# A change to a kernel

A Trainium2 kernel in raw Bass. Each change is traced through the code before it is run; then its result is given, and at the end why.

## The inputs

From the reference program:

~~~python
D_MODEL = 1024
BATCH = 1
SEQ = 512
DEPTH = 2
MEM_LEN = 256
EPS = 1e-6
ROPE_THETA = 500000.0
Q_BLOCK = 128
DIFF_HEADS = 8
DIFF_HEAD_DIM = 64
DIFF_V_DIM = 2 * DIFF_HEAD_DIM
DIFF_ROT_DIM = DIFF_HEAD_DIM // 4
DIFF_QK_WIDTH = DIFF_HEADS * 2 * DIFF_HEAD_DIM
DIFF_V_WIDTH = DIFF_HEADS * DIFF_V_DIM
DIFF_LAMBDA_STD = 0.1
MLA_HEADS = 8
MLA_Q_LORA = 512
MLA_KV_LORA = 256
MLA_NOPE_DIM = 64
MLA_ROPE_DIM = 32
MLA_V_DIM = 64
MLA_QK_DIM = MLA_NOPE_DIM + MLA_ROPE_DIM
MLA_V_WIDTH = MLA_HEADS * MLA_V_DIM
CROSS_HEADS = 4
CROSS_HEAD_DIM = 128
CROSS_WIDTH = CROSS_HEADS * CROSS_HEAD_DIM
N_BRANCHES = 3
FFN_HIDDEN = -(-8 * D_MODEL // (3 * 256)) * 256
IN_SIZES = (DIFF_QK_WIDTH, DIFF_QK_WIDTH, DIFF_V_WIDTH, MLA_Q_LORA, MLA_KV_LORA, MLA_ROPE_DIM, CROSS_WIDTH, N_BRANCHES * D_MODEL)
IN_COLS = sum(IN_SIZES)
IN_SPLIT_POINTS = tuple(sum(IN_SIZES[:j + 1]) for j in range(len(IN_SIZES) - 1))
kernel_name = "hybrid_diffattn_mla_memxattn_gated_trunk"
def setup_inputs(seed: int = 0) -> dict:
    key = jax.random.key(seed)
    ks = iter(jax.random.split(key, 32))
    def w(shape):
        return jax.random.normal(next(ks), shape, jnp.float32) * (shape[-2] ** -0.5)
    def gain(shape):
        return 1.0 + 0.02 * jax.random.normal(next(ks), shape, jnp.float32)
    x = jax.random.normal(next(ks), (BATCH, SEQ, D_MODEL), jnp.float32)
    mem = jax.random.normal(next(ks), (BATCH, MEM_LEN, D_MODEL), jnp.float32)
    offsets = jax.random.randint(next(ks), (BATCH, 1), 0, 1024, dtype=jnp.int32)
    positions = offsets + jnp.arange(SEQ, dtype=jnp.int32)[None, :]
    return {
        "x": x,
        "mem": mem,
        "positions": positions,
        "attn_norm_w": gain((DEPTH, D_MODEL)),
        "w_in": w((DEPTH, D_MODEL, IN_COLS)),
        "diff_lambda": DIFF_LAMBDA_STD * jax.random.normal(next(ks), (DEPTH, 4, DIFF_HEAD_DIM), jnp.float32),
        "diff_subln_w": gain((DEPTH, DIFF_V_DIM)),
        "w_o_diff": w((DEPTH, DIFF_V_WIDTH, D_MODEL)),
        "mla_q_norm_w": gain((DEPTH, MLA_Q_LORA)),
        "mla_w_uq": w((DEPTH, MLA_Q_LORA, MLA_HEADS * MLA_QK_DIM)),
        "mla_kv_norm_w": gain((DEPTH, MLA_KV_LORA)),
        "mla_w_ukv": w((DEPTH, MLA_KV_LORA, MLA_HEADS * (MLA_NOPE_DIM + MLA_V_DIM))),
        "w_o_mla": w((DEPTH, MLA_V_WIDTH, D_MODEL)),
        "mem_norm_w": gain((DEPTH, D_MODEL)),
        "w_mem_kv": w((DEPTH, D_MODEL, 2 * CROSS_WIDTH)),
        "w_o_cross": w((DEPTH, CROSS_WIDTH, D_MODEL)),
        "w_out": w((DEPTH, D_MODEL, D_MODEL)),
        "ffn_norm_w": gain((DEPTH, D_MODEL)),
        "w_gate_up": w((DEPTH, D_MODEL, 2 * FFN_HIDDEN)),
        "w_down": w((DEPTH, FFN_HIDDEN, D_MODEL)),
        "final_norm_w": gain((D_MODEL,)),
    }
def setup_inputs(seed=0):
    import zlib
    import numpy as np
    out = dict(_drawn_inputs(seed))
    spreads = {}
    factors = {'attn_norm_w': 2.793,
     'diff_subln_w': 4.478,
     'mla_q_norm_w': 8.0,
     'mla_kv_norm_w': 8.0,
     'mem_norm_w': 8.0,
     'ffn_norm_w': 2.901,
     'final_norm_w': 2.949}
    for name, (base, spread) in spreads.items():
        noise = np.random.default_rng([zlib.crc32(name.encode()), seed]).standard_normal(out[name].shape)
        drawn = base * np.exp(spread * noise) if base else spread * noise
        out[name] = __import__('jax').numpy.asarray(drawn.astype(out[name].dtype))
    for name, factor in factors.items():
        out[name] = (out[name] * factor).astype(out[name].dtype)
    return out
~~~

## The kernel

This version passes the check below. Parts that the changes do not touch are left out, as marked.

~~~python
import math
from contextlib import ExitStack
import numpy as np
import concourse.bass as bass
from concourse import mybir
F32 = mybir.dt.float32
F32R = mybir.dt.float32r
BF16 = mybir.dt.bfloat16
I32 = mybir.dt.int32
ACT = mybir.ActivationFunctionType
ALU = mybir.AluOpType
AX = mybir.AxisListType
P = 128
D = 1024
SEQ = 512
MEM = 256
# ... lines 17 to 19 left out
KD = D // P
NT = SEQ // P
# ... lines 22 to 30 left out
HALF = SEQ // 2
# ... lines 32 to 34 left out
CROSS_SCALE = 128 ** -0.5
C_CKV, C_XQ = 3584, 3872
T_DQ, T_DK, T_DV, T_CQ, T_XQ, T_GATE = 0, 8, 16, 24, 28, 32
MASKED = -3.0e38
LN_EXP = "natural_log_exp_and_others"
# ... lines 40 to 46 stand in the diff
CAUSAL = NT * (NT + 1) // 2 * P
G_ATTN, G_FFN, G_MEM, G_Q, G_KV, G_SUB, G_LAM, G_N = 0, 8, 16, 24, 28, 30, 31, 32
GAIN_COLS = DEPTH * G_N + KD
def q_off(t):
    return P * t * (t + 1) // 2
def k_off(j):
    return P * (NT * j - j * (j - 1) // 2)
class Tally:
    def __init__(self, sem, by, before=1, **stages):
        self.sem, self.by, self.start, total = sem, by, {}, 0
# ... lines 57 to 59 left out
        self.total, self.before = total, before
    def at(self, layer, stage, step=0, k=0):
        base, per = self.start[stage]
        return layer * self.total + step * per + (self.before + base + k)
# ... lines 64 to 68 left out
def build_trunk(nc, x, mem, x_rows, positions, w_in, w_ckv, diff_lambda, w_o_diff, mla_w_uq, mla_w_ukv, w_o_mla, w_mem_kv,
                w_o_cross, w_out, w_gate_up, w_down, gain_cols, out, table_scratch, x_scratch, gate_scratch, rstd_scratch, v_scratch, c_scratch):
    ctx = ExitStack()
    with ctx:
        def sem(name):
            return ctx.enter_context(nc.semaphore(name))
# ... lines 75 to 83 left out
        xT = here("xT", [P, KD, SEQ])
# ... lines 85 to 91 left out
        h_hi = here("h_hi", [P, KD, SEQ], F32R)
        h_lo = here("h_lo", [P, KD, SEQ], F32R)
        raw = [here(f"raw{s}", [P, KD * P]) for s in range(2)]
        w_hi = [here(f"w_hi{s}", [P, KD * P], F32R) for s in range(4)]
        w_lo = [here(f"w_lo{s}", [P, KD * P], F32R) for s in range(4)]
# ... lines 97 to 113 left out
        gains = here("gains", [P, P])
# ... lines 115 to 124 left out
        def at(name, offset, shape, dt=F32):
            return nc.alloc_sbuf_tensor_at(name, shape, dt, offset=base + offset)
# ... lines 127 to 130 left out
        mem_hi = at("mem_hi", 0, [P, KD, MEM], F32R)
# ... lines 132 to 136 left out
        memT = at("memT", 88 * KB, [P, KD, MEM])
# ... lines 138 to 141 left out
        T = 56 * KB
# ... lines 143 to 180 left out
        gate_n_raw = at("gate_n_raw", T + 5 * KB, [P, 2, SEQ])
# ... lines 182 to 185 left out
        x_ss, x_root, x_work = (at(n, 43 * KB + 64 * i, [P, NT]) for i, n in enumerate(("x_ss", "x_root", "x_work")))
# ... lines 187 to 194 left out
        x_row = at("x_row", 64 * KB, [P, NT, D])
        mem_square = at("mem_square", 24 * KB, [P, KD, MEM])
        y_out = nc.alloc_sbuf_tensor_at("y_out", [P, NT, D], F32, offset=h_at)
        proj = [bank("proj0"), bank("proj1")]
        score = [bank("score0"), bank("score1"), bank("score2")]
# ... lines 200 to 204 left out
        raw_full = [sem("raw_full0"), sem("raw_full1")]
        SLOTS = dict(N=(6, 1), C=(4, CROSS - 1), A=(5, 1), Z=(9, 1), B=(5, HEADS - 1), L=(5, 1), E=(8, 2), F=(4, 2), G=(4, FT // 2), H=(8, 4))
        slot_hi = Tally(sem("slot_hi"), "act", **SLOTS)
        assert sum(per * steps for per, steps in SLOTS.values()) % 4 == 0
        slot_lo = Tally(sem("slot_lo"), "pool", 2, **SLOTS)
        slot_done = Tally(sem("slot_done"), "pe", **SLOTS)
# ... lines 211 to 243 left out
        GATE = dict(N=(2, 1), A=(2, 1), Z=(1, 1), B=(2, HEADS - 1), L=(5, 1))
        gate_copied = Tally(sem("gate_copied"), "act", **GATE)
# ... lines 246 to 272 left out
        kv_ready = Tally(sem("kv_ready"), "ve", Z=(NT, 1))
# ... lines 274 to 284 left out
        gl_ready = Tally(sem("gl_ready"), "ve", N1=(1, 1))
        mem_loaded = Tally(sem("mem_loaded"), "act", H=(32, 1))
        memh_hi = Tally(sem("memh_hi"), "act", N1=(KD, 1))
        memh_lo = Tally(sem("memh_lo"), "ve", N1=(KD, 1))
# ... lines 289 to 293 left out
        oc_used = Tally(sem("oc_used"), "ve", E=(4, 2))
# ... lines 295 to 300 left out
        gate_used = Tally(sem("gate_used"), "ve", **HID)
        hid_ready = Tally(sem("hid_ready"), "ve", **HID)
        hid_split_hi = Tally(sem("hid_split_hi"), "act", **HID)
        hid_split = Tally(sem("hid_split"), "ve", **HID)
# ... lines 305 to 311 stand in the diff
        x_squared, x_rooted, x_root_ready, mem_squared, mem_added, mem_summed, mem_rooted, mem_sum_full, mem_rstd_done = (
            sem(n) for n in ("x_squared", "x_rooted", "x_root_ready", "mem_squared", "mem_added", "mem_summed", "mem_rooted", "mem_sum_full", "mem_rstd_done"))
        n_sum_high, n_sum_split = sem("n_sum_high"), sem("n_sum_split")
        half_done, half_added, half_squared, half_summed = (sem(n) for n in ("half_done", "half_added", "half_squared", "half_summed"))
        y_ready, y_flipped, y_copied, y_rstd, stored = (sem(n) for n in ("y_ready", "y_flipped", "y_copied", "y_rstd", "stored"))
        y_scaled = [sem("y_scaled0"), sem("y_scaled1")]
        vec_step = Tally(sem("vec_step"), "ve", N1=(4, 1), C=(2, CROSS), A=(1, 1), P=(14, 1), B=(13, HEADS - 1), L=(7, 1),
                         E=(4, 2), N2=(4, 1), G=(2, FT // 2))
        tallies = [
            sq_done, sq_added, sum_high, sum_split, slot_hi, slot_done, tile_done, uq_copied, k_nope_copied, mv_high, mv_split, mq_copied, low_copied, om_done, score_full, bias_ready,
            exp_done, prob_ready, flip_full, flip_hi, flip_read, att_full, att_read, kv_copied,
            mla_ready, diff_ready, qk_hi, qk_split, x_stored, x_loaded, mem_loaded, xq_copied, v_copied, v_flipped, v_stored, v_loaded, v_high, v_split, c_flipped, c_stored, c_loaded, c_high, c_split, gate_copied, *gate_stored, gate_n_stored,
# ... lines 324 to 329 left out
        def ring(stage, s, e=0):
            first, per = slot_done.start[stage]
            return (first + e * per + s) % 4
        def of_head(n, k):
            return ("Z", 0, (8, 0, 7)[k]) if n == 0 else ("B", n - 1, (0, 1, 3)[k])
        V, Q, K = range(3)
        def flip_of(h, k):
            return flip[k % 2]
        def half_of(h):
            return slice(64 * (h % 2), 64 * (h % 2) + 64)
        def rope_of(h):
            return slice(ROPE_M * (h % 4), ROPE_M * (h % 4) + ROPE_M)
        def start_counts(engine, by, started=()):
            for t in tallies:
                if t.by == by and t not in started:
                    engine.sem_inc(t.sem, 1)
# ... lines 346 to 357 stand in the diff
                half = ring(stage, s, step if stage == "B" else 0) % 2
                for col, src in parts:
                    sp.dma_start(raw[half][:, col:col + src.shape[1]], src).then_inc(raw_full[half], 16)
            def tiles(w, l, k0, k1, tile, width=P):
                v = w[l:l + 1, bass.ds(tile, 1), :, k0 * width:k1 * width]
                return v.rearrange("a t p c -> (a t p) c")
            def whole(w, l, tile):
                return (0, tiles(w, l, 0, 4, tile)), (4 * P, tiles(w, l, 4, 8, tile))
            def cross_slots(l, i):
                slot(l, "C", i, 0, *whole(w_in, l, i + (T_XQ + 1)))
                slot(l, "C", i, 1, *whole(w_mem_kv, l, i + 1))
                slot(l, "C", i, 2, *whole(w_mem_kv, l, i + (CROSS + 1)))
# ... lines 370 to 372 left out
            def wide(l, half):
                return (0, tiles(mla_w_ukv, l, 0, 1, half, 512)), (512, tiles(mla_w_ukv, l, 1, 2, half, 512))
            def gate(l, i):
                return whole(w_in, l, T_GATE + i)
            def store_values(l, h):
                sp.wait_ge(v_flipped.sem, v_flipped.at(l, "B", h, 1))
                sp.wait_ge(v_loaded.sem, v_loaded.at(l, "B", h))
                sp.dma_start(v_scratch[h % 2, :, :], v_turned[:, :]).then_inc(v_stored.sem, 16)
            def load_values(l, h):
                sp.wait_ge(v_stored.sem, v_stored.at(l, "B", h, 16))
                sp.wait_ge(v_split.sem, v_split.at(l, "B", h - 1))
                blocks = v_scratch[h % 2, :, :].rearrange("(a j) (t b i) -> b j t a i", a=4, t=NT, b=4)
                for b in range(4):
# ... lines 386 to 396 stand in the diff
                    load_x_row(0)
                    load_x_row(1)
# ... lines 399 to 406 stand in the diff
                for i in range(2):
                    slot(l, "A", 0, i, *gate(l, GATES_A + i))
                for s, (k, n) in enumerate(KV_ROWS):
                    slot(l, "A", 0, 2 + s, (0, tiles(w_ckv, l, k, k + n - 1, 0, KV_LORA + ROPE_M)),
                         ((n - 1) * (KV_LORA + ROPE_M), tiles(w_ckv, l, k + n - 1, k + n, 0, KV_LORA + ROPE_M)))
                slot(l, "Z", 0, 0, *whole(w_in, l, T_DQ))
                slot(l, "Z", 0, 1, *two_tiles(l, 4))
                slot(l, "Z", 0, 2, *two_tiles(l, 0))
                slot(l, "Z", 0, 3, *two_tiles(l, 2))
                slot(l, "Z", 0, 4, *gate(l, GATES_Z))
                slot(l, "Z", 0, 5, *wide(l, 0))
                slot(l, "Z", 0, 6, *wide(l, 1))
# ... lines 419 to 443 left out
                        slot(l, "E", jj, 2 * e, (0, tiles(w_o_mla, l, 0, 4, j)), (4 * P, tiles(w_o_cross, l, 0, 4, j)))
# ... lines 445 to 459 left out
            for n, t in enumerate((0, 2)):
                sp.wait_ge(y_scaled[0], n + 1)
                sp.dma_start(out[0, t * P:(t + 1) * P, :], y_out[:, t, :]).then_inc(stored, 16)
            sp.wait_ge(stored, 16 * NT)
        @block.gpsimd
        def _(pool):
# ... lines 466 to 471 left out
            for b in range(2):
                g.memset(pool_mark[:, b:b + 1], 0.0).then_inc(slot_lo.sem, 1)
# ... lines 474 to 487 left out
            g.memset(eps[:, :], EPS)
            step(g.memset(mask[:, :, :], 0.0))
            for half in range(2):
                step(g.affine_select(out=mask[:, half, :], in_=mask[:, half, :], compare_op=ALU.is_ge, fill=MASKED,
# ... lines 492 to 506 stand in the diff
                    pool.wait_ge(slot_hi.sem, r * 4 + (slot_hi.before + s + 5))
                    low(s)
        @block.tensor
        def _(pe):
            mm = nc.tensor.matmul
            start_counts(pe, "pe")
            def product(pieces):
                last = len(pieces) - 1
                for n, (o, sh, sl, mh, ml) in enumerate(pieces):
                    mm(o, sh, mh, start=n == 0, stop=False)
                    mm(o, sh, ml, start=False, stop=False)
                    ins = mm(o, sl, mh, start=False, stop=n == last)
                return ins
            def unit(l, stage, step, s, b, free, n, rhs, width=P, cols=SEQ, first=0, before=None, start=True, stop=True, w=None):
                pe.wait_ge(slot_lo.sem, slot_lo.at(l, stage, step, s + 1))
# ... lines 522 to 536 left out
            def unit_high_first(l, stage, step, s, b, free, rhs, cols=SEQ, before=None, between=None):
                pe.wait_ge(slot_hi.sem, slot_hi.at(l, stage, step, s + 1))
                pe.wait_ge(free[0].sem, free[1])
                w = ring(stage, s)
                o = (proj[b] if isinstance(b, int) else b)[:, 0:cols]
                for k in range(KD):
                    if before:
                        before(k)
                    rh, rl = rhs(k)
                    mm(o, w_hi[w][:, k * P:(k + 1) * P], rh, start=k == 0, stop=False)
                    mm(o, w_hi[w][:, k * P:(k + 1) * P], rl, start=False, stop=False)
                if between:
                    between()
                pe.wait_ge(slot_lo.sem, slot_lo.at(l, stage, step, s + 1))
                for k in range(KD):
                    ins = mm(o, w_lo[w][:, k * P:(k + 1) * P], rhs(k)[0], start=False, stop=k == KD - 1)
                return ins
            def h_rhs(k):
# ... lines 555 to 563 left out
            def causal_scores(l, h, n):
                pe.wait_ge(exp_done.sem, exp_done.at(l, "B", h, 4 * n))
                for b, group in enumerate(((3,), (2, 0), (1,))):
                    for t in group:
                        o = score[b][:, 384 * (t == 0):384 * (t == 0) + (t + 1) * P]
                        cols = slice(t * P, (t + 1) * P)
# ... lines 570 to 595 left out
            def latent_attend(l, h):
                pe.wait_ge(flip_read.sem, flip_read.at(l, "B", h, 3))
                pe.wait_ge(att_read.sem, att_read.at(l, "B", h))
                for j in range(NT):
                    cols = slice(k_off(j), k_off(j) + SEQ - j * P)
# ... lines 601 to 617 left out
            def latent_keys(l, banks):
# ... lines 619 to 621 left out
                for s, (k0, n) in enumerate(KV_ROWS):
                    w = ring("A", 2 + s)
                    pe.wait_ge(slot_lo.sem, slot_lo.at(l, "A", 0, 3 + s))
                    for t, b in enumerate(banks):
                        c = slice(t * P, (t + 1) * P)
                        for k in range(n):
                            o, m, first = b[:, 0:width], slice(k * width, (k + 1) * width), k0 + k == 0
# ... lines 629 to 656 left out
            def head(l, h):
# ... lines 658 to 660 left out
                unit(l, "B", h, 0, 0, (gate_copied, gate_copied.at(l, "B", h)) if h else (diff_ready, diff_ready.at(l, "B", 0, 2)),
                     KD, h_rhs, w=w(0)).then_inc(slot_done.sem, 1)
# ... lines 663 to 668 left out
                unit(l, "B", h, 1, 1, (ssq_read, ssq_read.at(l, "B", h)) if h else (v_copied, v_copied.at(l, "B", 0, 1)),
                     KD, h_rhs, w=w(1)).then_inc(slot_done.sem, 1)
# ... lines 671 to 681 left out
            def last_head(l, h):
                def gate(i, b, free):
                    unit(l, "L", 0, i, b, free, KD, h_rhs).then_inc(slot_done.sem, 1)
# ... lines 685 to 703 left out
                pe.wait_ge(slot_lo.sem, slot_lo.at(l, "E", jj, 2 * e + 1))
                pe.wait_ge(om_used.sem, om_used.at(l, "E", jj, e))
                pe.wait_ge(oc_used.sem, oc_used.at(l, "E", jj, e))
# ... lines 707 to 745 left out
            def project_xq(l, i):
                unit(l, "C", i, 0, 0, (kv_copied, kv_copied.at(l, "C", i + 1)), KD, h_rhs).then_inc(slot_done.sem, 1)
            def mem_rhs(k):
                return mem_hi[:, k, :], mem_lo[:, k, :]
            def project_mem(l, stage, step, s, b, free):
                unit(l, stage, step, s, b, free, KD, mem_rhs, cols=MEM).then_inc(slot_done.sem, 1)
            def project_cq(l, i):
                unit(l, "C", i, 3, 1, (kv_copied, kv_copied.at(l, "C", i + 1, 1)), KD, h_rhs).then_inc(slot_done.sem, 1)
# ... lines 754 to 762 left out
            def spread_x():
                pe.wait_ge(x_root_ready, 1)
                pe.wait_ge(ssq_read.sem, ssq_read.at(0, "N1"))
                for t in range(NT):
                    ins = mm(ssq[:, t * P:(t + 1) * P], x_root[:, t:t + 1].to_broadcast([P, P]), ident[:, :], start=True, stop=True)
                ins.then_inc(ssq_full.sem, 1)
            def spread_memory():
                pe.wait_ge(mem_rooted, 1)
                for t in range(NM):
                    ins = mm(att[:, t * P:(t + 1) * P], mem_root[:, t:t + 1].to_broadcast([P, P]), ident[:, :], start=True, stop=True)
# ... lines 773 to 804 stand in the diff
                    pe.wait_ge(pair_lo.sem, pair_lo.at(l, "A", 0, k + 1 - KD))
                unit(l, "N", 0, 0, 0, (kv_copied, kv_copied.at(l, "C")), KD, h_rhs, before=tile_split).then_inc(slot_done.sem, 1)
                unit(l, "N", 0, 1, score[1], (oc_used, oc_used.at(l, "E")), KD, h_rhs).then_inc(slot_done.sem, 1)
                pe.wait_ge(n_sum_split, 1)
                pe.wait_ge(ssq_read.sem, ssq_read.at(l, "N1"))
                mm(ssq[:, :], ones_r[:, :], q_sum_hi[:, :], start=True, stop=False)
                mm(ssq[:, :], ones_r[:, :], q_sum_lo[:, :], start=False, stop=True).then_inc(ssq_full.sem, 1)
                unit(l, "N", 0, 2, 1, (tile_ready, tile_ready.at(l, "C")), KD, h_rhs).then_inc(slot_done.sem, 1)
            def new_layer(l):
# ... lines 814 to 817 left out
                unit_high_first(l, "N", 0, 3, flip[0], (flip_read, flip_read.at(l, "N")), h_rhs).then_inc(slot_done.sem, 1)
                unit_high_first(l, "N", 0, 4, score[1], (gate_copied, gate_copied.at(l, "N", 0, 1)), mem_rhs, cols=MEM,
                                between=None if l else spread_x, before=lambda k: pe.wait_ge(memh_lo.sem, memh_lo.at(l, "N1", 0, k + 1))).then_inc(slot_done.sem, 1)
# ... lines 821 to 824 left out
            for l in range(DEPTH):
                new_layer(l)
                for i in range(CROSS - 1):
                    cross_scores(l, i)
                    if i == 0:
                        pe.wait_ge(gate_copied.sem, gate_copied.at(l, "N", 0, 2))
# ... lines 831 to 839 left out
                unit(l, "A", 0, 0, 0, (kv_copied, kv_copied.at(l, "C", CROSS)), KD, h_rhs).then_inc(slot_done.sem, 1)
# ... lines 841 to 864 left out
                for jj in range(2):
                    for e in range(4):
# ... lines 867 to 871 left out
                                pe.wait_ge(outs_split.sem, outs_split.at(l, "E", 0, SPLIT.index(k) + 1))
                        if e:
                            both(l, jj, e)
                        else:
                            unit(l, "E", jj, 2 * e, score[0], (om_used, om_used.at(l, "E", jj, e)), 4,
                                 lambda k: (outs_hi[:, 8 + k, :], outs_lo[:, 8 + k, :]), before=lambda k: split(8 + k)).then_inc(om_done.sem, 1)
                            unit(l, "E", jj, 2 * e, score[1], (oc_used, oc_used.at(l, "E", jj, e)), 4,
                                 lambda k: (outs_hi[:, 12 + k, :], outs_lo[:, 12 + k, :]), first=4 * P,
                                 before=lambda k: split(12 + k)).then_inc(slot_done.sem, 1)
# ... lines 881 to 889 left out
                                pe.wait_ge(mix_split.sem, mix_split.at(l, "E", 0, k + 1))
                        unit(l, "F", jj, e, e % 2, (tile_ready, tile_ready.at(l, "F", jj, e - 1)), KD,
                             lambda k: (mix_hi[:, k, :], mix_lo[:, k, :]), before=mixed).then_inc(slot_done.sem, 1)
                unit(l, "G", 0, 0, 0, (tile_ready, tile_ready.at(l, "F", 1, 3)), KD, h_rhs,
                     before=lambda k: pe.wait_ge(pair_lo.sem, pair_lo.at(l, "F", 0, k + 1))).then_inc(slot_done.sem, 1)
# ... lines 895 to 928 left out
            def last_down(half, c, n, k):
                w, o, cols = ring("H", 4 + c), proj[1 - half][:, 0:HALF], slice(half * HALF, (half + 1) * HALF)
# ... lines 931 to 957 left out
            for half in range(2):
                for c, n in enumerate(DOWN):
# ... lines 960 to 964 left out
                        sum_half(0)
            flip_half(1)
            sum_half(1)
        @block.scalar
# ... lines 969 to 974 stand in the diff
            def copy(out, in_):
                return sc.activation(out, in_, ACT.Copy)
            def split_ahead(l, stage, step, s, e=0):
                n = slot_hi.index(l, stage, step, s)
                act.wait_ge(slot_done.sem, slot_done.at(l, stage, step, s))
                q = s + AHEAD
                w = ring(stage, q, e)
                act.wait_ge(raw_full[w % 2], n * 16 + (AHEAD * 16 + (16 if w % 2 else 32)))
                copy(w_hi[w][:, :], raw[w % 2][:, :]).then_inc(slot_hi.sem, 1)
            def copy_gate(l, stage, step, s, b, k):
# ... lines 985 to 987 left out
                copy(gate_out[k % 2][:, :], proj[b][:, :]).then_inc(gate_copied.sem, 1)
            def store_gate(l, stage, step, k, i, first=0):
                act.wait_ge(gate_copied.sem, gate_copied.at(l, stage, step, k - first + 1))
                act.dma_start(gate_scratch[bass.ds(i, 1), :, :].rearrange("a p n -> (a p) n"), gate_out[k % 2][:, :]).then_inc(gate_stored[k % 2].sem, 16)
            def load_gates(l, jj, e):
                for g in range(3):
                    act.dma_start(gate_in[:, 3 * (e % 2) + g, :],
                                  gate_scratch[bass.ds(jj * 4 + (e + g * KD), 1), :, :].rearrange("a p n -> (a p) n")).then_inc(gate_loaded[e % 2].sem, 16)
# ... lines 996 to 1006 left out
            def flip_high(l, stage, step, k, dst, src):
                act.wait_ge(flip_full.sem, flip_full.at(l, stage, step, k + 1))
                copy(dst, src).then_inc(flip_hi.sem, 1)
# ... lines 1010 to 1146 left out
                act.wait_ge(gate_n_stored.sem, gate_n_stored.at(l, "N", 0, 32))
# ... lines 1148 to 1192 left out
            def memory_high(l, i):
                act.wait_ge(att_full.sem, att_full.at(l, "C", i))
                act.wait_ge(c_loaded.sem, c_loaded.at(l, "C", i))
                copy(v_hi[:, 0:NM, :], c_rows[:, :, :]).then_inc(c_high.sem, 1)
            def first_slot(s):
# ... lines 1198 to 1219 stand in the diff
                act.wait_ge(slot_done.sem, slot_done.at(l, "N", 0, 2 + 2 * i))
                copy(gate_n_raw[:, i, :], (score[1], flip[0])[i][:, :]).then_inc(gate_copied.sem, 1)
                store_early_gate(l, i)
            def store_early_gate(l, i):
                act.wait_ge(gate_copied.sem, gate_copied.at(l, "N", 0, i + 1))
                act.dma_start(gate_scratch[GATES_N + i, :, :], gate_n_raw[:, i, :]).then_inc(gate_n_stored.sem, 16)
# ... lines 1226 to 1230 left out
            def row_squares(rows, landed, sums, squared, t0, t1):
                for t in range(t0, t1):
                    act.wait_ge(landed[t], 16)
                    sc.activation(rows[:, t, :], rows[:, t, :], ACT.Square, scale=float(D) ** -0.5, accum_out=sums[:, t:t + 1]).then_inc(squared, 1)
            def memory_squares(k0, k1):
                for k in range(k0, k1):
                    sc.activation(mem_square[:, k, :], memT[:, k, :], ACT.Square, scale=float(D) ** -0.5).then_inc(mem_squared, 1)
# ... lines 1238 to 1255 stand in the diff
                    store_early_gate(l, 1)
                else:
                    act.wait_ge(tile_ready.sem, tile_ready.at(l, "C"))
                    act.dma_start(x_scratch[:, 6:8, :], xT[:, 6:8, :]).then_inc(x_stored.sem, 16)
                    act.wait_ge(sq_added.sem, sq_added.at(l, "C"))
                    copy(q_sum_hi[:, :], x_sum[:, :]).then_inc(n_sum_high, 1)
                    act.wait_ge(mem_loaded.sem, mem_loaded.at(l, "H"))
                    memory_tiles(l)
                    keep_gate(l, 0)
                    split_ahead(l, "N", 0, 1)
                    rms(l, "N1", 0, 0, r=rstd_x)
# ... lines 1267 to 1270 left out
                act.wait_ge(rstd_done.sem, rstd_done.at(l, "N1", 0, 1))
                if l == 0:
                    act.sem_inc(ssq_read.sem, 1)
                    act.sem_inc(rms_ready.sem, 1)
# ... lines 1275 to 1289 left out
            def later_cross(l, i, tile, first=False):
                if l:
                    tiles = bass.ds(2 * i, 2)
# ... lines 1293 to 1321 left out
                    act.wait_ge(x_stored.sem, x_stored.at(0, "N1", 0, 64))
# ... lines 1323 to 1325 left out
                act.wait_ge(rstd_stored.sem, rstd_stored.at(l, "N", 0, 16))
# ... lines 1327 to 1387 left out
                            act.wait_ge(gate_scaled.sem, gate_scaled.at(l, "E", jj, 3 * e + g + 1))
# ... lines 1389 to 1393 left out
                        act.wait_ge(mix_ready.sem, mix_ready.at(l, "E", jj, e + 1))
# ... lines 1395 to 1453 left out
            for half in range(2):
                cols, pair_t, t = slice(half * HALF, (half + 1) * HALF), slice(2 * half, 2 * half + 2), 2 * half + 1
# ... lines 1456 to 1467 left out
        def _(ve):
# ... lines 1469 to 1573 left out
            def out_qk(l, h, which, b, last=None):
                stage, step, s = of_head(h, which)
                ve.wait_ge(slot_done.sem, slot_done.at(l, stage, step, s + 1))
                last = last or (qk_split, qk_split.at(l, "B", h, 1 if which == K else 0))
# ... lines 1578 to 1586 left out
            def norm(l, stage, k0, src, gain, n, hi, lo):
                def low(k):
                    ve.wait_ge(pair_hi.sem, pair_hi.at(l, stage, 0, k0 + k + 1))
                    v.tensor_tensor(lo[:, k, :], pair[:, (k0 + k) % 2, :], hi[:, k, :].bitcast(F32), ALU.subtract).then_inc(pair_lo.sem, 1)
# ... lines 1591 to 1606 left out
                ve.wait_ge(outs_split_hi.sem, outs_split_hi.at(l, "E", 0, SPLIT.index(k) + 1))
# ... lines 1608 to 1684 left out
                ve.wait_ge(gate_loaded[b].sem, gate_loaded[b].at(l, "E", jj, 48 * (e // 2 + 1)))
# ... lines 1686 to 1708 left out
            def memory_low(l, i):
                ve.wait_ge(c_high.sem, c_high.at(l, "C", i))
                v.tensor_tensor(v_lo[:, 0:NM, :], c_rows[:, :, :], v_hi[:, 0:NM, :].bitcast(F32), ALU.subtract).then_inc(c_split.sem, 1)
# ... lines 1712 to 1714 left out
            def out_xq(l, stage, step):
                ve.wait_ge(slot_done.sem, slot_done.at(l, stage, step, 1))
                v.tensor_tensor(qT[:, :], proj[0][:, :], rstd_x[:, :], ALU.mult).then_inc(xq_copied.sem, 1)
            def out_v(l, h, b):
                stage, step, s = of_head(h, V)
                ve.wait_ge(slot_done.sem, slot_done.at(l, stage, step, s + 1))
                v.tensor_tensor(vT[:, :], proj[b][:, :], rstd_x[:, :], ALU.mult).then_inc(v_copied.sem, 1)
# ... lines 1722 to 1724 left out
            def out_cq(l, i, stage, step, s):
                ve.wait_ge(slot_done.sem, slot_done.at(l, stage, step, s + 1))
                v.tensor_tensor(one(cq_raw, i), proj[1][:, :], rstd_x[:, :], ALU.mult).then_inc(tile_ready.sem, 1)
            def out_residual(l, stage, step, k, s, b, tile, gain):
                ve.wait_ge(slot_done.sem, slot_done.at(l, stage, step, s))
                v.tensor_tensor(one(xT, tile), one(xT, tile), proj[b][:, :], ALU.add).then_inc(tile_ready.sem, 1)
                ve.wait_ge(tile_ready.sem, tile_ready.at(l, stage, step, k + 1))
                ve.wait_ge(pair_lo.sem, pair_lo.at(l, stage, step, k - 1))
                v.tensor_scalar(pair[:, k % 2, :], one(xT, tile), gains[:, bass.ds(tile + gain, 1)], None, ALU.mult).then_inc(pair_ready.sem, 1)
                ve.wait_ge(pair_hi.sem, pair_hi.at(l, stage, step, k + 1))
                v.tensor_tensor(one(h_lo, tile), pair[:, k % 2, :], one(h_hi, tile).bitcast(F32), ALU.subtract).then_inc(pair_lo.sem, 1)
# ... lines 1736 to 1738 left out
                pre[0] += 1
                ins.then_inc(pre_chain, 1)
                ve.wait_ge(pre_chain, pre[0])
            ve.wait_ge(in_gain, 16)
            for k in range(KD):
# ... lines 1744 to 1753 stand in the diff
                v.tensor_copy(pos_f[:, :], pos_i[:, :])
                for kind in range(2):
                    ins = v.tensor_tensor(freq_own[:, kind, :], freq_row[:, kind, :], ident[:, :], ALU.mult)
                now(ins)
                now(v.tensor_reduce(freq[:, :], freq_own[:, :, :], AX.X, ALU.add))
# ... lines 1759 to 1801 left out
            def new_layer(l):
                begin(l, "N1")
                def layer_gains():
                    v.tensor_copy(gl[:, :], gains[:, l * G_N:(l + 1) * G_N]).then_inc(gl_ready.sem, 1)
                    ve.wait_ge(gl_ready.sem, gl_ready.at(l, "N1", 0, 1))
                if l:
                    ve.wait_ge(n_sum_high, 1)
# ... lines 1809 to 1818 stand in the diff
                if l == 0:
                    add_memory(0, 2)
                    ve.wait_ge(x_rooted, 1)
                    newton(x_root, n=NT, work=x_work, sums=x_ss).then_inc(x_root_ready, 1)
                    add_memory(2, KD - 1)
                chain(v.memset(q_sum[:, :], 0.0))
                if l == 0:
                    ve.wait_ge(ssq_full.sem, ssq_full.at(l, "N1", 0, 1))
                    v.tensor_copy(rstd_x[:, :], ssq[:, :]).then_inc(rstd_done.sem, 1)
                else:
                    rms(l, "N1", 0)
                    newton(rstd_x).then_inc(rstd_done.sem, 1)
                ve.wait_ge(rstd_done.sem, rstd_done.at(l, "N1", 0, 1))
                out_xq(l, "N", 0)
                if l == 0:
                    ve.wait_ge(slot_done.sem, slot_done.at(l, "N", 0, 4))
                    v.tensor_copy(gate_n_raw[:, 1, :], flip[0][:, :]).then_inc(gate_copied.sem, 1)
# ... lines 1836 to 1924 left out
                        ve.wait_ge(sig_ready.sem, sig_ready.at(l, "E", jj, 3 * e + 1))
                        ve.wait_ge(om_done.sem, om_done.at(l, "E", jj, e + 1))
                        ve.wait_ge(mix_split.sem, mix_split.at(l, "E", jj, e))
                        v.tensor_tensor(mix[:, :], score[0][:, :], gates[1], ALU.mult).then_inc(om_used.sem, 1)
                        ve.wait_ge(sig_ready.sem, sig_ready.at(l, "E", jj, 3 * e + 2))
                        ve.wait_ge(slot_done.sem, slot_done.at(l, "E", jj, 2 * e + 1))
                        v.tensor_tensor(gates[2], score[1][:, :], gates[2], ALU.mult).then_inc(oc_used.sem, 1)
                        ve.wait_ge(oc_used.sem, oc_used.at(l, "E", jj, e + 1))
                        chain(v.tensor_tensor(mix[:, :], mix[:, :], gates[2], ALU.add))
                        ve.wait_ge(sig_ready.sem, sig_ready.at(l, "E", jj, 3 * e + 3))
                        ve.wait_ge(slot_done.sem, slot_done.at(l, "E", jj, 2 * e + 2))
                        v.tensor_tensor(gates[0], score[2][:, :], gates[0], ALU.mult).then_inc(od_used.sem, 1)
                        ve.wait_ge(od_used.sem, od_used.at(l, "E", jj, e + 1))
                        v.tensor_tensor(mix[:, :], mix[:, :], gates[0], ALU.add).then_inc(mix_ready.sem, 1)
                        ve.wait_ge(mix_split_hi.sem, mix_split_hi.at(l, "E", jj, e + 1))
# ... lines 1940 to 1942 left out
                ve.wait_ge(x_loaded.sem, x_loaded.at(l, "E", 0, 16))
# ... lines 1944 to 1990 left out
            for half in range(2):
                cols, t = slice(half * HALF, (half + 1) * HALF), 2 * half
# ... lines 1993 to 2014 left out
        for first, name in ((G_ATTN, "attn_norm_w"), (G_FFN, "ffn_norm_w"), (G_MEM, "mem_norm_w"), (G_Q, "mla_q_norm_w"),
                            (G_KV, "mla_kv_norm_w"), (G_SUB, "diff_subln_w")):
# ... lines 2017 to 2019 left out
    for first, rows in layout.items():
# ... lines 2021 to 2060 left out
~~~

## The check

Each version is built for the chip and then run in the instruction-level simulator with its race detector on. The run must end, and the outputs must be finite and agree with the reference within bounds. A version can fail by a data race, a semaphore race, a deadlock, NaN or inf, wrong values, a read of memory that it has not written, or a refusal by the build. The simulator fills memory that was never written with NaN and refuses most reads of bytes that still belong to an earlier tile. The race detector takes semaphore waits and drains, with what follows from them, as order. Queue order serves between TensorE's matmuls and transposes, except in the row-tile case below; on another engine it does not order a compute instruction's write after an earlier compute instruction's read, whatever the distance. It also counts as data races, when nothing orders them, two engines on one PSUM bank and 32-partition quadrant, reads included; two matmuls from different row tiles of one tiling mode into one bank and quadrant; and two Pool instructions in which different Q7 cores both read or both write the same 16 partitions, the cores being counted from each operand's start partition. A wait on an engine's compute instruction covers its earlier compute instructions. Most reads of SBUF or PSUM bytes last written under another tensor's name are refused, padding included.

## Change 1, to the kernel above

~~~diff
--- before.py
+++ after.py
@@ -40,7 +40,7 @@
 SQRT = "sqrt_and_others"
 SPLIT = (0, 1, 2, 3, 4, 5, 8, 9, 10, 6, 12, 13, 11, 14, 15, 7)
 AHEAD = 3
-WARM = 13
+WARM = 9
 GATES = 3 * KD
 GATES_N, GATES_A, GATES_Z, GATES_B, GATES_L = 0, 2, 4, 5, 19
 NOPE, ROPE_M, V_M = 64, 32, 64
@@ -305,7 +305,9 @@
         const_step, const_ready = sem("const_step"), sem("const_ready")
         in_gain, in_mem, in_pos, in_lam = (sem(n) for n in ("in_gain", "in_mem", "in_pos", "in_lam"))
         in_x_row = [sem(f"in_x_row{t}") for t in range(NT)]
-        in_x = [sem(f"in_x{quarter}") for quarter in range(4)]
+        in_x = [sem(f"in_x{k}") for k in range(KD)]
+        in_first = [sem(f"in_first{s}") for s in range(2)]
+        first_high, first_low = sem("first_high"), sem("first_low")
         pre_act = sem("pre_act")
         pre_chain = sem("pre_chain")
         pre_vec, tables_stored, rope_ready = (sem(n) for n in ("pre_vec", "tables_stored", "rope_ready"))
@@ -346,12 +348,10 @@
         block = ctx.enter_context(nc.Block())
         @block.sync
         def _(sp):
-            def load_x(quarter):
-                k = slice(quarter * 2, (quarter + 1) * 2)
-                sp.dma_start(xT[:, k, :], x[:, k, :]).then_inc(in_x[quarter], 16)
+            def load_x(k):
+                sp.dma_start(xT[:, k, :], x[:, k, :]).then_inc(in_x[k], 16)
             def load_x_row(t):
                 sp.dma_start(x_row[:, t, :], x_rows[:, t, :]).then_inc(in_x_row[t], 16)
-            load_x(0)
             def slot(l, stage, step, s, *parts):
                 sp.wait_ge(slot_lo.sem, slot_lo.at(l, stage, step, s - 1))
                 assert len(parts) == 2
@@ -386,11 +386,18 @@
                     rows = v_rows[h % 2][32 * b:32 * b + 32, :, :].rearrange("j t (a i) -> j t a i", a=4)
                     sp.dma_start(rows, blocks[b]).then_inc(v_loaded.sem, 16)
             for l in range(DEPTH):
-                slot(l, "N", 0, 0, *whole(w_in, l, T_XQ))
                 if l == 0:
-                    for quarter in range(1, 4):
-                        load_x(quarter)
-                slot(l, "N", 0, 1, *gate(l, GATES_N))
+                    sp.dma_start(raw[0][:, 0:4 * P], tiles(w_in, l, 0, 4, T_XQ)).then_inc(in_first[0], 16)
+                    for k in range(4):
+                        load_x(k)
+                    for half, tile in enumerate((T_XQ, T_GATE + GATES_N)):
+                        sp.sem_inc(raw_full[half], 16)
+                        sp.dma_start(raw[half][:, 4 * P:], tiles(w_in, l, 4, 8, tile)).then_inc(raw_full[half], 16)
+                    for k in range(4, KD):
+                        load_x(k)
+                else:
+                    slot(l, "N", 0, 0, *whole(w_in, l, T_XQ))
+                    slot(l, "N", 0, 1, *gate(l, GATES_N))
                 slot(l, "N", 0, 2, *whole(w_in, l, T_CQ))
                 if l == 0:
                     sp.dma_start(memT[:, :, :], mem[:, :, :]).then_inc(in_mem, 16)
@@ -399,8 +406,9 @@
                 slot(l, "N", 0, 3, *gate(l, GATES_N + 1))
                 if l == 0:
                     load_x_row(2)
+                slot(l, "N", 0, 4, *whole(w_mem_kv, l, 0))
+                if l == 0:
                     load_x_row(3)
-                slot(l, "N", 0, 4, *whole(w_mem_kv, l, 0))
                 slot(l, "N", 0, 5, *whole(w_mem_kv, l, CROSS))
                 with sp.Fori(0, CROSS - 1) as i:
                     cross_slots(l, i)
@@ -492,15 +500,20 @@
                                      base=0, pattern=[[-1, P]], channel_multiplier=1))
             g.memset(pool_mark[:, 2:3], 0.0).then_inc(const_ready, 1)
             total = slot_lo.total * DEPTH
-            def low(s):
-                for c in range(0, KD * P, 2 * P):
+            def low(s, first=0):
+                for c in range(first, KD * P, 2 * P):
                     cols = slice(c, c + 2 * P)
                     ins = g.tensor_tensor(w_lo[s][:, cols], raw[s % 2][:, cols], w_hi[s][:, cols].bitcast(F32), ALU.subtract)
                 ins.then_inc(slot_lo.sem, 1)
-            for s in range(1, 4):
+            pool.wait_ge(first_high, 2)
+            for c in range(0, 4 * P, 2 * P):
+                cols = slice(c, c + 2 * P)
+                g.tensor_tensor(w_lo[1][:, cols], raw[1][:, cols], w_hi[1][:, cols].bitcast(F32), ALU.subtract)
+            pool.wait_ge(slot_hi.sem, slot_hi.before + 2)
+            pool.wait_ge(slot_lo.sem, slot_lo.at(0, "N", 0, 1))
+            low(1, 4 * P)
+            for s in range(2, 4):
                 pool.wait_ge(slot_hi.sem, slot_hi.before + s + 1)
-                if s == 1:
-                    pool.wait_ge(slot_lo.sem, slot_lo.at(0, "N", 0, 1))
                 low(s)
             with pool.Fori(0, total // 4 - 1) as r:
                 for s in range(4):
@@ -773,32 +786,41 @@
                 ins.then_inc(mem_sum_full, 1)
             def first_layer():
                 l = 0
-                w, o = ring("N", 0), proj[0][:, :]
-                pe.wait_ge(slot_hi.sem, slot_hi.at(l, "N", 0, 1))
+                units = ((0, proj[0][:, :]), (1, score[1][:, :]))
+                pe.wait_ge(first_high, 1)
                 pe.wait_ge(kv_copied.sem, kv_copied.at(l, "C"))
+                pe.wait_ge(oc_used.sem, oc_used.at(l, "E"))
                 def high(k):
                     pe.wait_ge(pair_hi.sem, pair_hi.at(l, "A", 0, k + 1 - KD))
-                    mm(o, w_hi[w][:, k * P:(k + 1) * P], h_hi[:, k, :], start=k == 0, stop=False)
+                    for u, o in units:
+                        if k == 0 and u:
+                            pe.wait_ge(first_high, 2)
+                        if k == 4:
+                            pe.wait_ge(slot_hi.sem, slot_hi.at(l, "N", 0, u + 1))
+                        mm(o, w_hi[u][:, k * P:(k + 1) * P], h_hi[:, k, :], start=k == 0, stop=False)
                 def low_rows(k):
                     pe.wait_ge(pair_lo.sem, pair_lo.at(l, "A", 0, k + 1 - KD))
-                    return mm(o, w_hi[w][:, k * P:(k + 1) * P], h_lo[:, k, :], start=False, stop=k == KD - 1)
-                def low_weights(k):
-                    mm(o, w_lo[w][:, k * P:(k + 1) * P], h_hi[:, k, :], start=False, stop=False)
-                high(0)
-                low_rows(0)
-                high(1)
-                low_rows(1)
-                pe.wait_ge(slot_lo.sem, slot_lo.at(l, "N", 0, 1))
-                low_weights(0)
-                low_weights(1)
-                high(2)
-                low_weights(2)
-                for k in range(3, KD):
+                    for u, o in units:
+                        mm(o, w_hi[u][:, k * P:(k + 1) * P], h_lo[:, k, :], start=False, stop=False)
+                def low_weights(u, first, last):
+                    o = units[u][1]
+                    for k in range(first, last):
+                        ins = mm(o, w_lo[u][:, k * P:(k + 1) * P], h_hi[:, k, :], start=False, stop=k == KD - 1)
+                    return ins
+                for k in range(4):
+                    high(k)
+                    if k:
+                        low_rows(k - 1)
+                pe.wait_ge(first_low, 1)
+                low_weights(0, 0, 4)
+                for k in range(4, KD):
                     high(k)
                     low_rows(k - 1)
-                    low_weights(k)
-                low_rows(KD - 1).then_inc(slot_done.sem, 1)
-                unit_high_first(l, "N", 0, 1, score[1], (oc_used, oc_used.at(l, "E")), h_rhs).then_inc(slot_done.sem, 1)
+                low_rows(KD - 1)
+                pe.wait_ge(slot_lo.sem, slot_lo.at(l, "N", 0, 1))
+                low_weights(0, 4, KD).then_inc(slot_done.sem, 1)
+                pe.wait_ge(slot_lo.sem, slot_lo.at(l, "N", 0, 2))
+                low_weights(1, 0, KD).then_inc(slot_done.sem, 1)
                 unit_high_first(l, "N", 0, 2, 1, (tile_ready, tile_ready.at(l, "C")), h_rhs).then_inc(slot_done.sem, 1)
             def later_layer(l):
                 def tile_split(k):
@@ -969,6 +991,7 @@
         def _(act):
             sc = nc.scalar
             act.dma_start(gains[:, 0:GAIN_COLS], gain_cols[:, :]).then_inc(in_gain, 16)
+            act.dma_start(raw[1][:, 0:4 * P], w_in[0:1, bass.ds(T_GATE + GATES_N, 1), :, 0:4 * P].rearrange("a t p c -> (a t p) c")).then_inc(in_first[1], 16)
             opening = (pair_hi, slot_hi)
             for t in opening:
                 act.sem_inc(t.sem, 1)
@@ -1198,22 +1221,29 @@
                 act.wait_ge(raw_full[s % 2], 32 * (s // 2 + 1))
                 copy(w_hi[s][:, :], raw[s % 2][:, :]).then_inc(slot_hi.sem, 1)
             def first_tile(k):
-                act.wait_ge(in_x[k // 2], 16)
+                act.wait_ge(in_x[k], 16)
                 sc.activation(h_hi[:, k, :], xT[:, k, :], ACT.Copy, scale=gains[:, k:k + 1]).then_inc(pair_hi.sem, 1)
             def memory_tiles(l):
-                if l == 0:
-                    act.wait_ge(in_mem, 16)
                 for k in range(KD):
                     c = l * G_N + G_MEM + k
                     sc.activation(mem_hi[:, k, :], memT[:, k, :], ACT.Copy, scale=gains[:, c:c + 1]).then_inc(memh_hi.sem, 1)
             sc.preload_act_table_set(LN_EXP)
+            def first_half(s):
+                act.wait_ge(in_first[s], 16)
+                copy(w_hi[s][:, 0:4 * P], raw[s][:, 0:4 * P]).then_inc(first_high, 1)
+            def second_half(s):
+                act.wait_ge(raw_full[s], 32)
+                copy(w_hi[s][:, 4 * P:], raw[s][:, 4 * P:]).then_inc(slot_hi.sem, 1)
+            first_half(0)
             act.wait_ge(in_gain, 16)
             first_tile(0)
-            first_tile(1)
-            first_slot(0)
-            for k in range(2, KD):
+            first_half(1)
+            for k in range(1, 4):
                 first_tile(k)
-            first_slot(1)
+            for s in range(2):
+                second_half(s)
+            for k in range(4, KD):
+                first_tile(k)
             start_counts(act, "act", opening)
             act.wait_ge(const_ready, 4)
             def keep_gate(l, i):
@@ -1238,18 +1268,18 @@
             def new_layer(l):
                 if l == 0:
                     first_slot(2)
-                    memory_tiles(l)
+                    act.wait_ge(in_mem, 16)
+                    memory_squares(0, KD)
                     row_squares(x_row, in_x_row, x_ss, x_squared, 0, 2)
                     first_slot(3)
                     store_early_gate(l, 0)
                     act.dma_start(lam_in[:, :, :, :].rearrange("p l a d -> p (l a d)"),
                                   diff_lambda.rearrange("l a d -> (l a d)").partition_broadcast(P)).then_inc(in_lam, 16)
                     act.dma_start(pos_i[:, :], positions.partition_broadcast(P)).then_inc(in_pos, 16)
-                    memory_squares(0, 4)
-                    row_squares(x_row, in_x_row, x_ss, x_squared, 2, NT)
+                    row_squares(x_row, in_x_row, x_ss, x_squared, 2, 3)
+                    split_ahead(l, "N", 0, 1)
+                    row_squares(x_row, in_x_row, x_ss, x_squared, 3, NT)
                     root(x_ss, x_root, x_squared, NT, x_rooted)
-                    split_ahead(l, "N", 0, 1)
-                    memory_squares(4, KD)
                     split_ahead(l, "N", 0, 2)
                     root(att[:, 0:NM], mem_root, mem_summed, 1, mem_rooted)
                     split_ahead(l, "N", 0, 3)
@@ -1744,10 +1774,13 @@
                 ve.wait_ge(pair_hi.sem, k + 2)
                 v.scalar_tensor_tensor(h_lo[:, k, :], xT[:, k, :], gains[:, k:k + 1], h_hi[:, k, :].bitcast(F32),
                                        ALU.mult, ALU.subtract).then_inc(pair_lo.sem, 1)
-                if k == 1:
+                if k == 0:
+                    ve.wait_ge(first_high, 1)
+                    v.tensor_tensor(w_lo[0][:, 0:4 * P], raw[0][:, 0:4 * P], w_hi[0][:, 0:4 * P].bitcast(F32), ALU.subtract).then_inc(first_low, 1)
+                if k == 3:
                     ve.wait_ge(slot_hi.sem, slot_hi.at(0, "N", 0, 1))
                     ve.wait_ge(slot_lo.sem, slot_lo.at(0, "N"))
-                    v.tensor_tensor(w_lo[0][:, :], raw[0][:, :], w_hi[0][:, :].bitcast(F32), ALU.subtract).then_inc(slot_lo.sem, 1)
+                    v.tensor_tensor(w_lo[0][:, 4 * P:], raw[0][:, 4 * P:], w_hi[0][:, 4 * P:].bitcast(F32), ALU.subtract).then_inc(slot_lo.sem, 1)
             def rope_angles():
                 ve.wait_ge(const_ready, 4)
                 ve.wait_ge(in_pos, 16)
@@ -1809,10 +1842,19 @@
                     v.tensor_tensor(q_sum_lo[:, :], x_sum[:, :], q_sum_hi[:, :].bitcast(F32), ALU.subtract).then_inc(n_sum_split, 1)
                     layer_gains()
                 else:
-                    ve.wait_ge(slot_done.sem, slot_done.at(l, "N", 0, 2))
-                    v.tensor_copy(gate_n_raw[:, 0, :], score[1][:, :]).then_inc(gate_copied.sem, 1)
+                    ve.wait_ge(in_mem, 16)
+                def memory_tile(k):
+                    c = l * G_N + G_MEM + k
+                    v.tensor_scalar(mem_hi[:, k, :], memT[:, k, :], gains[:, c:c + 1], None, ALU.mult).then_inc(memh_hi.sem, 1)
+                if l == 0:
+                    memory_tile(0)
                 for k in range(KD):
                     c = l * G_N + G_MEM + k
+                    if l == 0 and k < KD - 1:
+                        memory_tile(k + 1)
+                    if l == 0 and k == 3:
+                        ve.wait_ge(slot_done.sem, slot_done.at(l, "N", 0, 2))
+                        v.tensor_copy(gate_n_raw[:, 0, :], score[1][:, :]).then_inc(gate_copied.sem, 1)
                     ve.wait_ge(memh_hi.sem, memh_hi.at(l, "N1", 0, k + 1))
                     v.scalar_tensor_tensor(mem_lo[:, k, :], memT[:, k, :], gains[:, c:c + 1],
                                            mem_hi[:, k, :].bitcast(F32), ALU.mult, ALU.subtract).then_inc(memh_lo.sem, 1)
~~~

### Trace

1. Hunks in order.
- `WARM` 13→9: a count.
- Semaphores: `in_x` goes from 4 to 8; `in_first` ×2, `first_high` and `first_low` are new.
- sync: x loads per tile; layer 0 loads slots N0 and N1 as half slots of `raw[0]`, `raw[1]`; `load_x_row(3)` moves after slot N4.
- gpsimd: `low(s, first)`; slot 1 is done in two halves.
- tensor: `first_layer` interleaves units 0 (`proj[0]`) and 1 (`score[1]`).
- scalar: DMA of half of `raw[1]`; `first_half`, `second_half`; memory squares earlier; `memory_tiles` gone from layer 0.
- vector: `w_lo[0]` in two halves; `mem_hi` now written on vector with `memh_hi` increments; the gate copy moves to k == 3.

2. Half loads. Does `raw_full` keep its counts? Per half there is `sp.sem_inc(raw_full[half], 16)` and then one DMA of +16, so 32, as a two-part slot gives. `second_half` waits 32. `first_slot(2)` waits 32*(2//2+1)=64: slots 0 and 2. `split_ahead(l,"N",0,1)` has n=1, q=4, w=0 and waits 16+48+32=96: slots 0, 2, 4. The first halves are counted on `in_first[s]`, one DMA each. Closed.

3. Is `raw` overwritten too soon? Slot 2 rewrites `raw[0]` after `slot_lo.at(l,"N",0,1)` = 3, which is two pool marks and the vector's second subtract; that covers the earlier subtract on the same engine. Slot 3 rewrites `raw[1]` after 4, the increment of `low(1, 4 * P)`, which covers the first-half Pool subtracts. The scalar-queue DMA is ordered through `in_first[1]`, `first_high` 2 and Pool. Closed.

4. Slot 0 and 1 splits. `low(1, 4*P)` runs c=512, 768; the first loop runs c=0, 256: all 1024 columns. Pool waits `first_high` 2, then `slot_hi.before + 2` = 3, then `slot_lo` 3. Vector reads `w_hi[0]` columns 0..511 after `first_high` 1, the rest after `slot_hi` 2. Vector's `slot_lo` increment waits for `slot_lo.at(0,"N")` = 2 and Pool's for 3, so these increments from two engines are in a fixed order. Closed by those two waits.

5. PE. k=0: unit 0 needs `first_high` 1, unit 1 needs 2. k=1: high, then `low_rows(0)`. k=4: `slot_hi` 2 and 3 for the second halves. `low_weights(0,0,4)` waits `first_low`; (0,4,8) waits `slot_lo` 3; unit 1 waits 4. k=7 ends with `low_rows(7)`, then the low weights. Each bank gets one start (k=0 high) and a stop at its last low weight. Does starting one group clear the other? The Trainium skill (PSUM) gives `first_mm` a zero region of one 2 KiB bank; the tiles are separate banks. `slot_done` rises by one per unit, as before. Closed.

6. Can PE's earlier `oc_used` wait hang? It is the vector's starting count. The printed vector preamble waits only on scalar, Pool and DMA, not PE. The scalar preamble has no PE wait either. No cycle in the printed lines.

7. x and x_row order. `first_tile(k)` waits `in_x[k]`; sync issues all eight loads before slot 2. `load_x_row(3)` follows slot 4, which waits `slot_lo` 5, i.e. `low(2)` after `first_slot(2)`, and scalar issues that before needing row 3. `split_ahead(…,1)` waits one finished unit, which needs no later scalar work. Slot 5 waits 6, fed by `first_slot(3)`. No cycle. Other readers of `xT` in omitted lines cannot be checked.

8. Memory squares earlier. `memT` is guarded by `in_mem` on scalar. `mem_square` covers 24–32 KB, `mem_hi` 0–8, `x_row` 64–80, `memT` 88–96: disjoint. `mem_squared` still gets 8. `gate_n_raw` runs 61–65 KB, so index 1 (63–65) overlaps row 0 of `x_row`; its writer on vector comes after `ve.wait_ge(x_rooted, 1)`, after all squares. Index 0 (61–63) does not overlap. Closed.

9. `memory_tile` operands: SBUF fp32 `memT`, a `[P,1]` fp32 scalar from `gains`, output F32R. Legal for vector; the product is that of the scalar Copy with scale. `in_gain` was waited for earlier on vector. Data order to `mem_lo`: a wait on `memh_hi` follows.

10. Who increments `memh_hi`? It is `Tally(sem("memh_hi"), "act", N1=(KD, 1))` with `before` 1, so scalar's `start_counts(act, "act", opening)` gives it +1; `opening` holds only `pair_hi` and `slot_hi`. That +1 must exist, since the last wait in layer 0 is `memh_hi.at(0,"N1",0,8)` = 9 against 8 tile increments. Formerly scalar made all nine, in one queue. Now vector makes eight and scalar one. Is scalar's +1 ordered before vector's?
- Vector's preamble waits `pair_hi` up to k+2 = 9: `first_tile(7)`. `start_counts` comes after that instruction on scalar, so the wait does not cover it.
- `in_mem` comes from a sync DMA whose last wait is `slot_lo` 3, from vector itself, which had waited `slot_hi` 2. All are before `start_counts`.
- The `slot_done` wait on vector now sits at k == 3, after tiles 0..4.
- `begin`, and the preamble lines after the rope table, are left out; no printed line orders it.

11. Consequence at the first trip. k=0: vector issues `memory_tile(0)`, `memory_tile(1)`, then waits `memh_hi` 2. Scalar's 1 plus tile 0 can meet it, and so can tiles 0 and 1 without scalar's. At k=3 the wait for 5 can be met by the start plus tiles 0–3, or by tiles 0–4. Tile k is complete either way, so the data are right; the semaphore, however, has two unordered incrementers and the wait is met by different increments. At k=7 all nine are needed.

12. Does `gate_copied` have the same shape? Scalar gives its start; vector's first copy raises it to 2, and its second follows `x_rooted` and `rstd_done`, so after scalar's start. The wait for 2 therefore always needs the start and copy 0. That one closes, and the contrast shows what `memh_hi` lacks. Layer 1's scalar increments come long after.

13. Weighing. Staging, counts, banks and addresses close. What remains is `memh_hi`: eight vector increments beside scalar's unordered starting one, with the run-ahead tile letting waits 2..8 be met two ways. Values would be right and nothing hangs, so the forecast is a semaphore race at the first `memh_hi` wait on vector, unless an omitted line on vector already waits for scalar past `start_counts`.

Verdict before the run: it fails with a semaphore race (chance of passing: 40 in 100).

### Result

The version failed with a semaphore race.

~~~text
SemaphoreRace: DVE (I-12994) waits for semaphore $176 memh_hi >= 2, which can be met by Activation (I-9846) (incremented it to 1), DVE (I-12991) (incremented it to 2) and also by DVE (I-12991) (incremented it to 2), DVE (I-12992) (incremented it to 3): on hardware the wait may pass after either.
~~~

## Trying a fix

Steps 10 and 11 found it: Activation (I-9846) is scalar's unordered start of `memh_hi`, $176; DVE (I-12991) and (I-12992) are tiles 0 and 1, so 2 is met either way. The tally's "act" should be "ve", putting the start ahead of the tiles on vector.

~~~diff
--- before.py
+++ after.py
@@ -285,5 +285,5 @@
         gl_ready = Tally(sem("gl_ready"), "ve", N1=(1, 1))
         mem_loaded = Tally(sem("mem_loaded"), "act", H=(32, 1))
-        memh_hi = Tally(sem("memh_hi"), "act", N1=(KD, 1))
+        memh_hi = Tally(sem("memh_hi"), "ve", N1=(KD, 1))
         memh_lo = Tally(sem("memh_lo"), "ve", N1=(KD, 1))
         outs_split_hi = Tally(sem("outs_split_hi"), "act", E=(16, 1))
~~~

Vector's starting count and its eight tile increments now come from one engine in order; the total stays nine, and a tile ahead of a wait is ordered after the counted ones. Vector's start call is not printed, but PE's first waits need its counts, so it likely precedes `new_layer`. Layer 1's scalar increments come much later. Left are a hidden use of the owner name and a second fault, perhaps over the earlier memory squares. Chance of passing: 70 in 100.

The patched version passed the check.

The run confirms that ownership by "ve" removes the race in the simulator; the patched version was not run on a chip. The patch cures the fault for the check and gives up nothing that the change set out to do. The place of vector's start call remains a guess at left-out lines, marked "likely". A wait on vector for scalar's starting count before `memory_tile(0)` would be another place to mend.

## Why change 1 failed

The case turns on the rule for a wait for at least a count, where every increment is 1 as here: an increment that the wait did not count is safe only when it is ordered after that wait, or after the increments that the wait counted. In the run the wait for 2 counted scalar's start and tile 0. Tile 1's increment is issued ahead of that wait and is ordered after tile 0's, but not after scalar's start, so it had neither order. Before the change scalar made the start and all eight tile increments in one queue, which protected these lines.

A chip's data would likely be unharmed (not run): the code makes a count of k + 2 imply at least k + 1 tiles, and the Trainium skill (PSUM) calls VectorE's queue strict FIFO, so tile k is finished either way.

On a chip. Only the checker objects to this; by the code and the pages no harm to the result on a chip follows (not run).

The trace in hindsight. The forecast was right. Step 10 decided it, finding that the +1 stays with scalar while vector makes the eight tile increments, and step 11 named the very wait. Both hold. Step 10 rested on left-out lines for `begin`, the rest of the vector preamble and `memh_hi`'s place in `tallies`; step 2 on the unprinted `index`. The failing result settles that no omitted line orders scalar's start first. The patched version's pass also lets the staging, bank and address checks of steps 2 to 9 stand, in the simulator.

To carry over. When increments of a semaphore move to another engine, check who still gives its starting count. Moving that count too, or making the new engine wait for it before its own first increment, is enough. So is any other order that puts each uncounted increment after the wait or after the counted increments, as `gate_copied` in step 12 shows. Look hardest where the new engine runs one increment ahead of its waits.
